# A change to a kernel

A Trainium2 kernel in raw Bass. Each change is traced through the code before it is run; then its result is given, and at the end why.

## The inputs

From the reference program:

~~~python
D_MODEL = 1024
BATCH = 1
SEQ = 1024
DEPTH = 1
MEM_TOKENS = 256
EPS = 1e-6
GLA_HEADS = 4
GLA_DK = 64
GLA_DV = 128
GLA_GATE_RANK = 16
GLA_GATE_NORM = 16.0
GLA_CHUNK = 64
MLA_HEADS = 8
MLA_Q_RANK = 256
MLA_KV_RANK = 128
MLA_NOPE = 64
MLA_ROPE = 32
MLA_QK = MLA_NOPE + MLA_ROPE
MLA_V = 64
ROPE_THETA = 10000.0
Q_BLOCK = 128
XA_HEADS = 4
XA_HEAD_DIM = 128
D_FF = 2816
CONV_W = 3
GLA_QK_W = GLA_HEADS * GLA_DK
GLA_V_W = GLA_HEADS * GLA_DV
MLA_OUT_W = MLA_HEADS * MLA_V
MIX_WIDTH = GLA_V_W + MLA_OUT_W
IN_SPLITS = (GLA_QK_W, GLA_QK_W, GLA_V_W, GLA_GATE_RANK, GLA_V_W, MLA_Q_RANK, MLA_KV_RANK, MLA_ROPE)
IN_WIDTH = int(sum(IN_SPLITS))
IN_SPLIT_POINTS = tuple(int(p) for p in np.cumsum(IN_SPLITS)[:-1])
DEPTH_2 = 2
CHUNK = 64
QBLOCK = 128
MAX_STREAM_OFFSET = 4096
D_SSD = D_MODEL
SSD_HEADDIM = 64
SSD_HEADS = D_SSD // SSD_HEADDIM
SSD_GROUPS = 4
D_STATE = 128
SSD_CONV = 4
SSD_CHUNK = CHUNK
D_CONV = D_MODEL
CONF_KERNEL = 31
DIFF_HEADS = 8
DIFF_DK = 64
def setup_inputs(seed=0):
    out = dict(first_inputs(seed))
    for name, value in second_inputs(seed + 1).items():
        if name != "x":
            out[name + "_2"] = value
    return out
def setup_inputs(seed=0):
    import zlib
    import numpy as np
    out = dict(_drawn_inputs(seed))
    spreads = {}
    factors = {'norm_mix': 2.765,
     'gla_out_norm': 5.186,
     'mla_q_a_norm': 8.0,
     'mla_kv_a_norm': 8.0,
     'mla_q_norm': 8.0,
     'mla_k_norm': 8.0,
     'norm_xa': 8.0,
     'norm_mem': 8.0,
     'xa_q_norm': 8.0,
     'xa_k_norm': 8.0,
     'norm_ffn': 3.36,
     'ffn_conv_b': 5.027,
     'a_conv_b_2': 25.656,
     'a_d_skip_2': 165.812,
     'a_dw_b_2': 6.758,
     'a_ln_w_2': 36.339,
     'a_ln_b_2': 64.0,
     'c_q_norm_w_2': 6.177,
     'c_k_norm_w_2': 5.464,
     'c_lq1_2': 38.576,
     'c_lk1_2': 64.0,
     'c_lq2_2': 2.827,
     'c_lk2_2': 23.245,
     'c_subln_w_2': 189.902,
     'a_norm_w_2': 4.607,
     'a_dt_bias_2': 46.655,
     'a_a_log_2': 27.16,
     'a_ssd_norm_w_2': 41.311}
    for name, (base, spread) in spreads.items():
        noise = np.random.default_rng([zlib.crc32(name.encode()), seed]).standard_normal(out[name].shape)
        drawn = base * np.exp(spread * noise) if base else spread * noise
        out[name] = __import__('jax').numpy.asarray(drawn.astype(out[name].dtype))
    for name, factor in factors.items():
        out[name] = (out[name] * factor).astype(out[name].dtype)
    return out
~~~

## The kernel

This version passes the check below. Parts that the changes do not touch are left out, as marked.

~~~python
from contextlib import ExitStack
import numpy as np
import concourse.bass as bass
from concourse import mybir
ALU = mybir.AluOpType
ACT = mybir.ActivationFunctionType
AX = mybir.AxisListType.X
F32 = mybir.dt.float32
F32R = mybir.dt.float32r
I32 = mybir.dt.int32
U32 = mybir.dt.uint32
P = 128
SEQ = 1024
D = 1024
KD = D // P
TT = SEQ // P
HALF = 512
# ... lines 18 to 21 left out
GLA_HEADS, GLA_DK, GLA_DV, GLA_CHUNK, GLA_NORM = 4, 64, 128, 64, 16.0
MLA_HEADS, MLA_NOPE, MLA_ROPE, MLA_V = 8, 64, 32, 64
MLA_QK = MLA_NOPE + MLA_ROPE
MLA_QR, MLA_KVR = 256, 128
XA_HEADS, XA_HD = 4, 128
# ... lines 27 to 30 left out
DIFF_HEADS, DIFF_DK, DIFF_DV = 8, 64, 128
ROT = DIFF_DK // 4
LAM_INIT = 0.8 - 0.6 * float(np.exp(-0.3))
# ... lines 34 to 37 left out
FFN_PARTS = (8, 7, 7)
# ... lines 39 to 48 left out
COLS, ROWS = {}, {}
# ... lines 50 to 55 left out
    COLS[_name] = _at
# ... lines 57 to 65 left out
class Steps:
    def __init__(self, eng, sem, n=0):
        self.eng, self.sem, self.n, self.base = eng, sem, n, 0
    def __call__(self, ins, wait=True):
# ... lines 70 to 75 left out
    def enter(self, trip, per):
        self.before, self.per, self.base = self.n, per, trip * per
    def leave(self, trips):
        assert self.n - self.before == self.per, (self.n - self.before, self.per)
        self.base, self.n = 0, self.before + self.per * trips
def over_tiles(eng, first, last, body):
# ... lines 82 to 86 left out
    if pairs > 1:
        with eng.Fori(0, pairs) as i:
            body(i * 2 + n, n % 2, i + n // 2)
            body(i * 2 + (n + 1), (n + 1) % 2, i + (n + 1) // 2)
        n += 2 * pairs
# ... lines 92 to 97 stand in the diff
    def load(n, slot, turn):
        if not isinstance(n, int) or n >= 2:
            sp.wait_ge(k.w_split, n * 2 - 2)
        sp.dma_start(k.w_raw[slot][:], k.stream[n]).then_inc(k.w_loaded[slot], 16)
    over_tiles(sp, first, last, load)
def stream_splits(k, pool, first, last):
    three_d = lambda ap: ap.rearrange("p (q c) -> p q c", c=P)
    one = k.ones.unsqueeze(1).broadcast_to([P, KD, P])
# ... lines 106 to 116 left out
def product3(pe, out, w_hi, w_lo, x_hi, x_lo, start, stop):
    pe.matmul(out, w_hi, x_hi, start=start, stop=False)
    pe.matmul(out, w_hi, x_lo, start=False, stop=False)
    return pe.matmul(out, w_lo, x_hi, start=False, stop=stop)
def linear_tile(k, pe, n, slot, turn, x_hi, x_lo, kt, width=SEQ, ready=None):
    pe.wait_ge(k.w_split, n * 2 + 2)
    if not isinstance(n, int) or n >= 2:
        pe.wait_ge(k.acc_free[slot], turn)
    for c in range(0, width, HALF):
        w = min(HALF, width - c)
        for q in range(kt):
            if ready is not None and c == 0:
                pe.wait_ge(ready[0], ready[1] + q + 1)
            mm = product3(pe, k.acc[:, slot, c:c + w], k.w_hi[slot][:, q * P:(q + 1) * P],
                          k.w_lo[slot][:, q * P:(q + 1) * P], x_hi[:, q, c:c + w], x_lo[:, q, c:c + w],
                          q == 0, q == kt - 1)
    mm.then_inc(k.lin_done, 1)
class Norm:
    def __init__(self, k, x, gain, x_hi, x_lo, scratch, rstd, width=SEQ, stats=True, loaded=None):
        self.k, self.x, self.gain, self.x_hi, self.x_lo = k, x, gain, x_hi, x_lo
        self.scratch, self.rstd, self.width, self.stats, self.loaded = scratch, rstd, width, stats, loaded
        self.squared, self.summed, self.total, self.root, self.full, self.hi, self.lo = k.norm_sems
# ... lines 139 to 144 stand in the diff
                act.wait_ge(self.loaded[j], 16)
            if j >= 2:
                act.wait_ge(self.summed, (KD - 1) * self.u + max(1, j - 2))
            act.activation(sq[j % 2], self.x[:, j, :], ACT.Square).then_inc(self.squared, 1)
        act.wait_ge(self.total, self.u + 1)
        act.activation(self.rstd, self.k.aux[:, 0:self.width], ACT.Ln, scale=1.0 / D, bias=self.k.eps[:, 0:1]).then_inc(self.root, 1)
        act.wait_ge(self.root, 2 * self.u + 1)
        act.activation(self.rstd, self.rstd, ACT.Exp, scale=-0.5).then_inc(self.root, 1)
# ... lines 153 to 156 left out
        sq, acc, full = self.scratch[0:2], self.scratch[2], self.scratch[3:5]
# ... lines 158 to 179 left out
def block_projections(k):
    a, b = STREAM["w_in"]
    x_hi, x_lo, projA, projG = k.x_hi, k.x_lo, k.projA, k.projG
    scratch = [projG[:, j, :] for j in (8, 9, 10, 6, 7)]
    norm = Norm(k, k.h, COLS["norm_mix"], x_hi, x_lo, scratch, projG[:, 11, :], loaded=k.x_loaded)
# ... lines 185 to 216 left out
            def silu_gate(n, slot, turn):
                act.wait_ge(k.lin_done, n + 1)
                settle(k, act)
                act.activation(projG[:, n - 4, :], k.acc[:, slot, :], ACT.Silu).then_inc(k.acc_free[slot], 1)
# ... lines 221 to 248 left out
            def evacuate(n, slot, turn):
                dve.wait_ge(k.lin_done, n + 1)
                settle(k, dve)
                dst = projA[:, n, :] if isinstance(n, int) and n < 4 else projG[:, n - 4, :]
                dve.tensor_copy(dst, k.acc[:, slot, :]).then_inc(k.acc_free[slot], 1)
# ... lines 254 to 257 left out
    def __init__(self, k, name, src, x_hi, x_lo, kt, loaded=None):
        self.src, self.x_hi, self.x_lo, self.kt, self.loaded = src, x_hi, x_lo, kt, loaded
        self.hi, self.lo = k.own(f"{name}_hi"), k.own(f"{name}_lo")
        self.ready = (self.lo, 0)
# ... lines 262 to 271 left out
def block_residual(k, name, x_hi, x_lo, kt, split=None, reload=None, store=None):
# ... lines 273 to 321 left out
def block_gla(k):
# ... lines 323 to 333 left out
    square = k.at("gla_square", 138.25, [P, GLA_DV])
    stat = k.at("gla_stat", 138.75, [P, 8])
    NC = SEQ // GLA_CHUNK
    acc = k.acc.rearrange("p s c -> p (s c)")
    aux = k.aux
# ... lines 339 to 343 left out
    with k.nc.Block() as block:
# ... lines 345 to 349 left out
        def _(pe):
            pe.wait_ge(s["gla_loaded"], 48)
            for p in range(2):
# ... lines 353 to 369 left out
                for c in range(NC):
                    lo = GLA_CHUNK * (c % 2)
# ... lines 372 to 409 left out
                    mm.then_inc(s["o_done"], 1)
# ... lines 411 to 416 stand in the diff
                act.wait_ge(s["logits"], p + 1)
                step(act.activation(t1[:], acc[:, 0:SEQ], ACT.Abs, bias=bias))
                step(act.activation(t1[:], t1[:], ACT.Exp, scale=-1.0))
                act.activation(t1[:], t1[:], ACT.Ln, bias=1.0).then_inc(s["log_decay"], 1)
                act.wait_ge(s["v_turned"], p + 1)
                act.activation(v_tok[:].rearrange("p t c -> p (t c)"), aux[:, :], ACT.Copy).then_inc(s["v_copied"], 1)
# ... lines 423 to 428 left out
                for t in range(TT):
                    act.wait_ge(s["o_done"], 8 * p + t + 1)
                    for hh in range(2):
                        step(act.activation(square[:], aux[:, hh * HALF:hh * HALF + P], ACT.Square,
                                            accum_out=stat[:, hh:hh + 1]))
# ... lines 434 to 438 left out
                    act.activation(o_sb[:, t % 2, P:2 * P], aux[:, HALF:HALF + P], ACT.Copy,
                                   scale=stat[:, 5:6]).then_inc(s["o_scaled"], 1)
        @block.vector
        def _(dve):
# ... lines 443 to 447 left out
            for p in range(2):
                q, kk = projG[:, p, :], projG[:, 2 + p, :]
                bias = k.cols[:, COLS["gate_b"] + p:COLS["gate_b"] + p + 1]
# ... lines 451 to 473 left out
                for t in range(TT):
# ... lines 475 to 479 left out
                    if t % 4 == 3:
                        g = t // 4
                        dve.wait_ge(s["o_turned"], 8 * p + t + 1)
                        for hh in range(2):
                            cols = slice(g * HALF, (g + 1) * HALF)
# ... lines 485 to 490 left out
GROUPS = [(t, g) for t in range(TT) for g in groups_of(t)]
FIRST_GROUP = [sum(len(groups_of(u)) for u in range(t)) for t in range(TT + 1)]
NG = len(GROUPS)
def masked_scores(pe, out, q, keys, t, ident, mask):
    for c in range(0, t * P, HALF):
        w = min(HALF, t * P - c)
        pe.matmul(out[:, c:c + w], q, keys[:, c:c + w], start=True, stop=True)
    own = slice(t * P, (t + 1) * P)
    pe.matmul(out[:, own], q, keys[:, own], start=True, stop=False)
    return pe.matmul(out[:, own], ident, mask, start=False, stop=True)
def block_mla(k):
# ... lines 502 to 510 left out
    vt = k.at("mla_v", 96, [P, TT, MLA_V])
    pT = k.at("mla_pT", 98, [P, 2, HALF])
    w_uq = k.at("mla_w_uq", 102, [P, 2, MLA_HEADS * MLA_QK])
    w_ukv = k.at("mla_w_ukv", 108, [P, MLA_HEADS * (MLA_NOPE + MLA_V)])
    square = k.at("mla_square", 112, [P, 3, SEQ])
    k_rot = k.at("mla_k_rot", 124, [P, TT, MLA_ROPE])
    rt = k.at("mla_rt", 125, [P, 4, TT, MLA_ROPE // 2])
    st = k.at("mla_stats", 127, [P, 32, TT])
    acc = k.acc
    aux = k.aux
    scale = MLA_QK ** -0.5
# ... lines 522 to 538 left out
    with k.nc.Block() as block:
# ... lines 540 to 544 left out
        def _(pe):
# ... lines 546 to 556 left out
            def scores(h, t):
# ... lines 558 to 613 left out
        def copy_turned(eng, h, i):
# ... lines 615 to 617 left out
            eng.wait_ge(s["turned"], h * NG + (i + 1))
            if i >= 2:
                eng.wait_ge(s["pv_done"], h * NG + (i - 1))
            src, dst = aux[:, b * HALF:b * HALF + w], pT[:, b, 0:w]
            ins = eng.activation(dst, src, ACT.Copy) if b else eng.tensor_copy(dst, src)
# ... lines 623 to 628 stand in the diff
                act.wait_ge(s["stats_in"], which + 1)
                act.activation(dst, src, ACT.Ln).then_inc(s["chain_act"], 1)
                act.wait_ge(s["chain_act"], which + 1)
                act.activation(dst, dst, ACT.Exp, scale=-0.5).then_inc(s["stats_out"], 1)
            estimate(0, st[:, 8:10, :], st[:, 0:2, :])
            with act.Fori(0, MLA_HEADS) as h:
                for tp in range(4):
# ... lines 636 to 641 left out
                for t in range(TT):
# ... lines 643 to 646 left out
                    act.activation(pr[:, t % 2, 0:n], acc[:, t % 2, 0:n], ACT.Exp, scale=scale, bias=st[:, 24 + t % 2, 0:1],
                                   accum_out=st[:, 26, t:t + 1]).then_inc(s["exped"], 1)
# ... lines 649 to 656 left out
        def _(dve):
            step = Steps(dve, s["chain"])
# ... lines 659 to 677 left out
            dve.tensor_scalar(st[:, 2:4, :], st[:, 2:4, :], 1.0 / MLA_QK, None, ALU.mult).then_inc(s["o_read"], 1)
            dve.wait_ge(s["o_read"], 1)
            n0 = step.n
            PER = 23
# ... lines 682 to 710 left out
                    dve.tensor_scalar(st[:, 24 + t % 2, 0:1], st[:, 28 + t % 2, 0:1], -scale, None, ALU.mult).then_inc(s["maxed"], 1)
# ... lines 712 to 726 left out
                dve.tensor_copy(mix[:, 4 + j, :], acc[:, j % 2, :]).then_inc(s["mixed"], 1)
# ... lines 728 to 731 left out
    norm = Norm(k, mem, COLS["norm_mem"], m_hi, m_lo, [k.mem_scratch[:, i, :] for i in range(5)],
                k.mem_scratch[:, 5, :], width=MEM, loaded=[k.mem_loaded] * KD)
# ... lines 734 to 757 left out
            def evacuate(n, slot, turn):
                dve.wait_ge(k.lin_done, n + 1)
                dst = (kk if n - a < 4 else v)[:, (n - a) % 4, :]
                dve.tensor_copy(dst, k.acc[:, slot, 0:MEM]).then_inc(k.acc_free[slot], 1)
# ... lines 762 to 765 left out
    x_hi, x_lo, kk, v_f = k.x_hi, k.x_lo, k.xk, k.xv_f
    q = k.at("xa_qs", 80, [P, XA_HEADS, SEQ])
    sc = k.at("xa_scratch", 96, [P, 6, SEQ])
    norm = Norm(k, k.h, COLS["norm_xa"], x_hi, x_lo, [sc[:, i, :] for i in range(5)], sc[:, 5, :])
    pr = k.at("xa_p", 96, [P, 2, XA_HEADS * MEM])
    pT = k.at("xa_pT", 104, [P, 2, SEQ])
# ... lines 772 to 776 left out
    st = k.at("xa_st", 136, [P, 32])
    acc, aux = k.acc, k.aux
    scale = XA_HD ** -0.5
# ... lines 780 to 909 left out
                dve.tensor_scalar(st[:, 4 * r:4 * r + 4], st[:, 16:20], -scale, None, ALU.mult).then_inc(s["maxed"], 1)
# ... lines 911 to 915 left out
                dve.tensor_copy(pT[:, r, :], aux[:, 0:SEQ]).then_inc(s["copied"], 1)
# ... lines 917 to 922 left out
    tiles = FFN_PARTS[part]
    first_tile = sum(FFN_PARTS[:part])
    x_hi, x_lo, g_hi, g_lo = k.x_hi, k.x_lo, k.g_hi, k.g_lo
    gate = k.at(f"ffn_gate{part}", 128, [P, SEQ + 2])
    conv = k.at(f"ffn_conv{part}", 132.25, [P, SEQ])
    prod = k.at(f"ffn_prod{part}", 136.25, [P, SEQ])
    norm = None
    if part == 0:
        sc = k.at("ffn_scratch", 64, [P, 6, SEQ])
        norm = Norm(k, k.h, COLS["norm_ffn"], x_hi, x_lo, [sc[:, i, :] for i in range(5)], sc[:, 5, :])
# ... lines 933 to 967 left out
            step = Steps(dve, s["chain"], 2 * first_tile)
# ... lines 969 to 980 left out
                dve.wait_ge(s["silued"], i + (first_tile + 1))
# ... lines 982 to 986 left out
def block_conv_branch(k):
    a, b = STREAM["conf_in"]
    x_hi, x_lo, uc, z = k.x_hi, k.x_lo, k.uc, k.z
# ... lines 990 to 996 left out
    norm = Norm(k, k.h, COLS["a_norm"], x_hi, x_lo, [sc[:, i, :] for i in range(5)], sc[:, 5, :])
# ... lines 998 to 1000 left out
    acc, aux = k.acc, k.aux
    with k.nc.Block() as block:
# ... lines 1003 to 1013 left out
        def _(pe):
            norm.on_tensor(pe)
            def tile(n, slot, turn):
                linear_tile(k, pe, n, slot, turn, x_hi, x_lo, KD,
                            ready=norm.ready if isinstance(n, int) and n == a else None)
# ... lines 1019 to 1031 left out
        def _(act):
            norm.on_scalar(act)
            def gates(j, i, u):
# ... lines 1035 to 1040 left out
                act.sem_inc(k.acc_free[slot], 1)
                slot = (a + 3 * u + 2) % 2
                act.wait_ge(k.lin_done, n + 3)
                settle(k, act)
                act.activation(z[:, j, :], acc[:, slot, :], ACT.Silu).then_inc(k.acc_free[slot], 1)
# ... lines 1046 to 1051 stand in the diff
                act.wait_ge(s["centred"], j + 1)
                if j:
                    act.wait_ge(s["total2"], j)
                act.activation(sq[:], uc[:, j, :], ACT.Square).then_inc(s["squared"], 1)
            act.wait_ge(s["total2"], KD)
            act.activation(rstd[:], aux[:, SEQ:2 * SEQ], ACT.Ln, scale=1.0 / D, bias=k.eps[:, 1:2]).then_inc(s["root"], 1)
            act.wait_ge(s["root"], 1)
            act.activation(rstd[:], rstd[:], ACT.Exp, scale=-0.5).then_inc(s["root"], 1)
            for j in range(KD):
                act.wait_ge(s["scaled"], j + 1)
                act.activation(uc[:, j, :], uc[:, j, :], ACT.Silu, scale=k.cols[:, COLS["ln_w"] + j:COLS["ln_w"] + j + 1],
                               bias=k.cols[:, COLS["ln_b"] + j:COLS["ln_b"] + j + 1]).then_inc(s["silued"], 1)
# ... lines 1064 to 1104 left out
def block_ssd(k):
    a_dt, a = STREAM["dt_in"]
    b = STREAM["ssd_in"][1]
    x_hi, x_lo, y = k.x_hi, k.x_lo, k.y_a
    cv = k.at("ssd_cv", 96, [P, 4, SEQ])
    raw = k.at("ssd_raw", 112, [P, SEQ + 3])
# ... lines 1111 to 1123 left out
    acc, aux = k.acc, k.aux
# ... lines 1125 to 1130 left out
    with k.nc.Block() as block:
# ... lines 1132 to 1138 left out
        def _(pe):
# ... lines 1140 to 1148 left out
            with pe.Fori(0, SSD_GROUPS) as g:
# ... lines 1150 to 1166 left out
                for c in range(TT):
                    cols = slice(c * P, (c + 1) * P)
# ... lines 1169 to 1187 left out
                    for j in range(2):
                        mm = pe.transpose(aux[:, (2 + j) * HALF + (c % 4) * P:(2 + j) * HALF + (c % 4 + 1) * P],
                                          ysb[:, 2 * j:2 * j + 2, :].rearrange("p h c -> p (h c)"), k.ident)
# ... lines 1191 to 1193 left out
                    mm = pe.matmul(aux[:, c:c + HALF], k.ones, cv[:, 0, c:c + HALF], start=True, stop=True)
# ... lines 1195 to 1200 stand in the diff
            act.sem_inc(k.acc_free[a_dt % 2], 1)
            act.activation(a_neg[:], k.rows[:, ROWS["a_log"]:ROWS["a_log"] + 16], ACT.Exp).then_inc(s["dt_act"], 1)
# ... lines 1203 to 1205 left out
            act.activation(w2, w2, ACT.Exp, scale=-1.0).then_inc(s["dt_act"], 1)
# ... lines 1207 to 1213 left out
            with act.Fori(0, SSD_GROUPS) as g:
                for i in range(4):
# ... lines 1216 to 1220 left out
                    act.sem_inc(k.acc_free[slot], 1)
                    act.wait_ge(s["conved"], g * 4 + (i + 1))
                    act.activation(cv[:, i, :], cv[:, i, :], ACT.Silu).then_inc(s["silued"], 1)
                for j in range(2):
                    slot = (a + 4 + j) % 2
                    act.wait_ge(k.lin_done, g * 6 + (a + 5 + j))
                    settle(k, act)
# ... lines 1228 to 1233 stand in the diff
                    act.wait_ge(s["dec_ready"], g * TT + (c + 1))
                    act.activation(dec[:], dec[:], ACT.Exp).then_inc(s["exped"], 1)
                for j in range(2):
                    settle(k, act)
                    act.wait_ge(s["mult"], g * 4 + (3 + j))
                    act.activation(cv[:, j, :], y[:, g * 2 + j, :], ACT.Square).then_inc(s["sq_done"], 1)
# ... lines 1240 to 1244 left out
        def _(dve):
# ... lines 1246 to 1273 left out
            PER = 4 * 3 + TT * 4 + (TT - 2)
# ... lines 1275 to 1303 left out
                    dve.tensor_tensor(dec[:], dec[:], cbm[:].unsqueeze(1).broadcast_to([P, 4, P]), ALU.mult).then_inc(s["mixed"], 1)
# ... lines 1305 to 1329 left out
                            dve.tensor_tensor(yy, yy, aux[:, (2 + j) * HALF:(3 + j) * HALF], ALU.mult).then_inc(s["mult"], 1)
# ... lines 1331 to 1340 left out
def block_diff(k):
    a, b = STREAM["odd_in"]
    x_hi, x_lo, o = k.x_hi, k.x_lo, k.o_diff
    raw = k.at("diff_raw", 96, [P, 3, SEQ])
    qn = k.at("diff_qn", 108, [P, SEQ])
    kn = k.at("diff_kn", 112, [P, SEQ])
    vt = k.at("diff_v", 116, [P, TT, P])
    e = k.at("diff_e", 120, [P, 2, SEQ])
# ... lines 1349 to 1368 stand in the diff
        def _(sp):
# ... lines 1370 to 1372 left out
            stream_splits(k, pool, a, b)
# ... lines 1374 to 1387 stand in the diff
                pe.wait_ge(s["weighed"], h * TT + (t + 1))
# ... lines 1389 to 1395 stand in the diff
                bb = i % 2
                pe.wait_ge((s["pt0"], s["pt1"])[bb], h * (NG // 2) + (i // 2 + 1))
# ... lines 1398 to 1431 stand in the diff
                            t = 2 * tp + u
                            mm = pe.transpose(acc[:, j, t * P:(t + 1) * P], zt[:, u, j * P:(j + 1) * P], k.ident)
# ... lines 1434 to 1453 stand in the diff
            w = len(g) * P
# ... lines 1455 to 1461 stand in the diff
        def _(act):
            norm.on_scalar(act)
            act.wait_ge(s["lam_steps"], 2)
# ... lines 1465 to 1515 stand in the diff
            lq, lk = (k.rows[:, ROWS[r]:ROWS[r] + 2 * DIFF_DK] for r in ("lq1", "lk1"))
            dve.tensor_tensor(lam[:, 0:2 * DIFF_DK], lq, lk, ALU.mult).then_inc(s["lam_steps"], 1)
            dve.wait_ge(s["lam_steps"], 1)
            dve.tensor_reduce(lam[:, 2 * DIFF_DK:2 * DIFF_DK + 2], lam[:, 0:2 * DIFF_DK].rearrange("p (m c) -> p m c", m=2), AX, ALU.add).then_inc(s["lam_steps"], 1)
            dve.wait_ge(s["lam_act"], 1)
            dve.tensor_tensor(neg_lam, lam[:, 2 * DIFF_DK + 3:2 * DIFF_DK + 4], lam[:, 2 * DIFF_DK + 2:2 * DIFF_DK + 3], ALU.subtract).then_inc(s["lam_steps"], 1)
            dve.wait_ge(s["lam_steps"], 3)
            dve.tensor_scalar(neg_lam, neg_lam, -LAM_INIT, None, ALU.add).then_inc(s["lam_steps"], 1)
            for n, ins in enumerate((
# ... lines 1525 to 1528 left out
                    lambda: dve.tensor_scalar(c_eps, c_lam, c_lam, EPS, ALU.mult, ALU.mult))):
                dve.wait_ge(s["lam_steps"], 4 + n)
                ins().then_inc(s["lam_steps"], 1)
            dve.wait_ge(s["lam_steps"], 9)
# ... lines 1533 to 1539 stand in the diff
                z8 = zf.rearrange("p (g c) -> p g c", c=DIFF_DK)
                z4 = zf.rearrange("p (u g c) -> p u g c", u=2, g=4)
                for tp in range(4):
                    dve.wait_ge(s["z_copied"], h * 4 + (tp + 1))
                    step(dve.tensor_tensor(sq[:].rearrange("p u c -> p (u c)"), zf, zf, ALU.mult))
                    step(dve.tensor_reduce(st[:, 16:24], sq[:].rearrange("p u (g c) -> p (u g) c", c=DIFF_DK), AX, ALU.add))
                    dve.tensor_scalar(st[:, 0:8], st[:, 16:24], 1.0 / DIFF_DK, EPS, ALU.mult, ALU.add).then_inc(s["ss_in"], 1)
# ... lines 1547 to 1557 left out
                    dve.wait_ge(s["ss_out"], h * 4 + (tp + 1))
                    newton_rsqrt(step, st[:, 8:16], st[:, 0:8], st[:, 24:32])
                    dve.tensor_tensor(z8, z8, st[:, 8:16].unsqueeze(2).broadcast_to([P, 8, DIFF_DK]), ALU.mult).then_inc(s["z_ready"], 1)
# ... lines 1561 to 1586 stand in the diff
                    dve.wait_ge(s["exped"], h * 16 + 2 * (t + 1))
                    step(dve.reciprocal(st[:, 46:48], st[:, 42:44]))
# ... lines 1589 to 1591 left out
                    dve.scalar_tensor_tensor(e[:, 0, 0:n], e[:, 1, 0:n], st[:, 49:50], e[:, 0, 0:n], ALU.mult, ALU.add).then_inc(s["weighed"], 1)
                    if t + 1 < TT:
                        tile_max(t + 1)
                    if t:
                        read_out(t - 1)
# ... lines 1597 to 1612 stand in the diff
class Kernel:
    pass
# ... lines 1615 to 1631 left out
        k.acc = whole.enter_context(nc.psum_tensor("acc", [P, 2, SEQ], F32))
        k.aux = whole.enter_context(nc.psum_tensor("aux", [P, 4 * HALF], F32))
        k.h = sbuf("h", [P, KD, SEQ])
        k.w_raw = [sbuf(f"w_raw{i}", [P, KD * P]) for i in (0, 1)]
        k.w_hi = [sbuf(f"w_hi{i}", [P, KD * P], F32R) for i in (0, 1)]
        k.w_lo = [sbuf(f"w_lo{i}", [P, KD * P], F32R) for i in (0, 1)]
        k.cols = sbuf("cols", [P, N_COLS])
        k.rows = sbuf("rows", [P, N_ROWS])
        k.mats = sbuf("mats", [P, 5 * P])
        k.ident, k.ones, k.upto, k.causal, k.blocked = (k.mats[:, i * P:(i + 1) * P] for i in range(5))
# ... lines 1642 to 1647 left out
        def at(name, kib, shape, dt=F32):
            return nc.alloc_sbuf_tensor_at(name, shape, dt, offset=arena + int(kib * 1024))
        k.at = at
        k.w_loaded = [k.sem(f"w_loaded{i}") for i in (0, 1)]
        k.w_split, k.lin_done = k.sem("w_split"), k.sem("lin_done")
        k.acc_free = [k.sem(f"acc_free{i}") for i in (0, 1)]
# ... lines 1654 to 1659 left out
        k.x_hi, k.x_lo = at("x1_hi", 0, [P, KD, SEQ], F32R), at("x1_lo", 32, [P, KD, SEQ], F32R)
# ... lines 1661 to 1677 left out
        k.x_hi, k.x_lo = at("x2_hi", 0, [P, KD, SEQ], F32R), at("x2_lo", 32, [P, KD, SEQ], F32R)
# ... lines 1679 to 1681 left out
        k.x_hi, k.x_lo = at("x3_hi", 0, [P, KD, SEQ], F32R), at("x3_lo", 32, [P, KD, SEQ], F32R)
        for part, tiles in enumerate(FFN_PARTS):
# ... lines 1684 to 1687 left out
        k.x_hi, k.x_lo = at("x4_hi", 0, [P, KD, SEQ], F32R), at("x4_lo", 32, [P, KD, SEQ], F32R)
# ... lines 1689 to 1700 left out
        k.x_hi, k.x_lo = at("x5_hi", 0, [P, KD, SEQ], F32R), at("x5_lo", 32, [P, KD, SEQ], F32R)
# ... lines 1702 to 1715 left out
def lay_out(i):
# ... lines 1717 to 1722 left out
    tiles = [weight_tiles(np.concatenate([cq, ckv, small, q, kk, v, og], axis=1)), weight_tiles(i["w_out"][0]),
             weight_tiles(xkv), weight_tiles(i["xa_w_q"][0]), weight_tiles(i["xa_w_o"][0])]
    gate, up = weight_tiles(i["ffn_w_gate"][0]), weight_tiles(i["ffn_w_up"][0])
# ... lines 1726 to 1733 left out
    tiles += [np.stack(three, axis=1).reshape(24, P, KD * P), weight_tiles(np.concatenate([dt, z(D, P - 16)], axis=1))]
    xt, zt = weight_tiles(xbc), weight_tiles(za)
    order = [n for g in range(SSD_GROUPS) for n in (2 * g, 2 * g + 1, 8 + g, 12 + g)]
    tiles += [np.concatenate([xt[order[4 * g:4 * g + 4]], zt[2 * g:2 * g + 2]]) for g in range(SSD_GROUPS)]
# ... lines 1738 to 1744 stand in the diff
    taps = lambda w: w.reshape(w.shape[0], -1, P).transpose(2, 1, 0)
    cols = [col(i[n]) for n in ("norm_mix", "norm_xa", "norm_mem", "norm_ffn", "a_norm_w_2", "c_norm_w_2", "gla_gate_b",
                                "gla_out_norm", "mla_q_a_norm", "mla_kv_a_norm", "xa_q_norm", "xa_k_norm", "ffn_conv_b")]
    cols += [taps(i["ffn_conv_w"][0]).reshape(P, -1), taps(i["a_conv_w_2"][0])[:, order].reshape(P, -1),
             col(i["a_conv_b_2"])[:, order], taps(i["a_dw_w_2"][0]).reshape(P, -1)]
    cols += [col(i[n]) for n in ("a_dw_b_2", "a_ln_w_2", "a_ln_b_2", "a_ssd_norm_w_2", "c_subln_w_2")]
# ... lines 1751 to 1756 left out
    before = r[:, None] <= r[None, :]
# ... lines 1758 to 1761 left out
    turned = lambda p: np.asarray(p).reshape(TT, P).T
# ... lines 1763 to 1779 left out
~~~

## The check

Each version is built for the chip and then run in the instruction-level simulator with its race detector on. The run must end, and the outputs must be finite and agree with the reference within bounds. A version can fail by a data race, a semaphore race, a deadlock, NaN or inf, wrong values, a read of memory that it has not written, or a refusal by the build. The simulator fills memory that was never written with NaN and refuses most reads of bytes that still belong to an earlier tile.

## Change 1, to the kernel above

~~~diff
--- before.py
+++ after.py
@@ -92,6 +92,8 @@
     while n < last:
         body(n, n % 2, n // 2)
         n += 1
+def load_log_exp(act):
+    act.preload_act_table_set("natural_log_exp_and_others")
 def settle(k, eng):
     eng.wait_ge(k.eps_set, 2)
 def stream_loads(k, sp, first, last):
@@ -139,6 +141,7 @@
         self.u, k.norms = k.norms, k.norms + 1
         self.ready = (self.lo, KD * self.u)
     def on_scalar(self, act):
+        load_log_exp(act)
         sq, full = self.scratch[0:2], self.scratch[3:5]
         for j in range(KD):
             if self.loaded is not None:
@@ -411,6 +414,7 @@
                 turn(TT - 1)
         @block.scalar
         def _(act):
+            load_log_exp(act)
             step = Steps(act, s["gla_act"])
             for p in range(2):
                 bias = k.cols[:, COLS["gate_b"] + p:COLS["gate_b"] + p + 1]
@@ -623,6 +627,7 @@
             ins.then_inc((s["pt0"], s["pt1"])[b], 1)
         @block.scalar
         def _(act):
+            load_log_exp(act)
             for q in range(3):
                 act.activation(square[:, q, :], projA[:, q, :], ACT.Square).then_inc(s["squares"], 1)
             def estimate(which, src, dst):
@@ -1046,6 +1051,7 @@
             with act.Fori(0, KD // 2) as i:
                 gates(i * 2, i, 0)
                 gates(i * 2 + 1, i, 1)
+            load_log_exp(act)
             act.wait_ge(s["total"], 1)
             act.activation(mu[:], aux[:, 0:SEQ], ACT.Copy, scale=1.0 / D).then_inc(s["mean"], 1)
             for j in range(KD):
@@ -1195,6 +1201,7 @@
                 mm.then_inc(s["gtotal"], 1)
         @block.scalar
         def _(act):
+            load_log_exp(act)
             act.wait_ge(k.lin_done, a_dt + 1)
             act.activation(cv[0:16, 0, :], acc[0:16, a_dt % 2, :], ACT.Copy).then_inc(s["dt_out"], 1)
             act.wait_ge(s["dt_out"], 1)
@@ -1228,6 +1235,7 @@
                     act.activation(y[:, g * 2 + j, :], acc[:, slot, :], ACT.Silu).then_inc(s["z_done"], 1)
                     act.wait_ge(s["z_done"], g * 2 + (j + 1))
                     act.sem_inc(k.acc_free[slot], 1)
+                load_log_exp(act)
                 act.wait_ge(s["turned"], g * 3 + 2)
                 act.activation(btok[:].rearrange("p t c -> p (t c)"), aux[:, SEQ:2 * SEQ], ACT.Copy).then_inc(s["bcopied"], 1)
                 for c in range(TT):
@@ -1349,20 +1357,24 @@
     zt = k.at("diff_z", 128, [P, 2, 256])
     sq = k.at("diff_sq", 130, [P, 2, 256])
     pT = k.at("diff_pT", 132, [P, 2, HALF])
-    osb = k.at("diff_osb", 136, [P, 2, P])
-    rt = k.at("diff_rt", 137, [P, 4, 2, 32])
-    st = k.at("diff_st", 138, [P, 96])
-    osq = k.at("diff_osq", 138.5, [P, P])
+    osb = k.at("diff_osb", 136, [P, TT, P])
+    rt = k.at("diff_rt", 140, [P, 4, 2, 32])
+    st = k.at("diff_st", 141, [P, 96])
+    osq = k.at("diff_osq", 141.5, [P, P])
     sc = k.at("diff_scratch", 96, [P, 6, SEQ])
-    lam = k.at("diff_lam", 139, [P, 2 * DIFF_DK + 8])
+    lam = k.at("diff_lam", 142, [P, 2 * DIFF_DK + 8])
     norm = Norm(k, k.h, COLS["c_norm"], x_hi, x_lo, [sc[:, i, :] for i in range(5)], sc[:, 5, :])
     acc, aux = k.acc, k.aux
     scale = DIFF_DK ** -0.5
-    names = ("lam_steps lam_act copied gate_done v_turned v_copied z_turned z_copied chain act_chain ss_in ss_out z_ready qk_turned qn_ready kn_ready "
+    names = ("lam_steps lam_act copied half_done silued v_turned v_copied z_turned z_copied chain act_chain ss_in ss_out z_ready qk_turned qn_ready kn_ready "
              "scores maxed exped weighed turned pt0 pt1 pv_done o_read ostat oscaled o_turned mixed init").split()
     s = {n: k.own(f"d_{n}") for n in names}
     cosT, sinT = k.rope[3], k.rope[2]
     gains = k.rows[:, ROWS["diff_qk"]:ROWS["diff_qk"] + 256]
+    streamed, turned = aux[:, 0:HALF], aux[:, HALF:3 * HALF]
+    turned_bank = (aux[:, HALF:2 * HALF], aux[:, 2 * HALF:3 * HALF])
+    weighed = aux[:, 3 * HALF:3 * HALF + P]
+    V, GATE, Q, K = range(4)
     neg_lam, c_lam, c_eps = (lam[:, 2 * DIFF_DK + i:2 * DIFF_DK + i + 1] for i in (4, 5, 6))
     with k.nc.Block() as block:
         @block.sync
@@ -1374,14 +1386,26 @@
         @block.tensor
         def _(pe):
             norm.on_tensor(pe)
-            pe.wait_ge(norm.lo, norm.ready[1] + KD)
+            def half(h, i, c, ready=None):
+                n = h * 4 + (a + i)
+                slot = (a + i) % 2
+                if c == 0:
+                    pe.wait_ge(k.w_split, n * 2 + 2)
+                if ready is None:
+                    pe.wait_ge(s["copied"], h * 8 + (2 * i + c))
+                cols = slice(c * HALF, (c + 1) * HALF)
+                for q in range(KD):
+                    if ready is not None:
+                        pe.wait_ge(ready[0], ready[1] + q + 1)
+                    mm = product3(pe, streamed, k.w_hi[slot][:, q * P:(q + 1) * P], k.w_lo[slot][:, q * P:(q + 1) * P],
+                                  x_hi[:, q, cols], x_lo[:, q, cols], q == 0, q == KD - 1)
+                mm.then_inc(k.lin_done if c else s["half_done"], 1)
             def scores(h, t):
-                if t:
-                    pe.wait_ge(s["exped"], h * 16 + 2 * t)
                 for m in range(2):
+                    if t:
+                        pe.wait_ge(s["exped"], h * 16 + (2 * t - 1 + m))
                     r = slice(64 * m, 64 * m + 64)
-                    mm = masked_scores(pe, acc[:, m], qn[r, t * P:(t + 1) * P], kn[r], t, k.ident, k.blocked)
-                mm.then_inc(s["scores"], 1)
+                    masked_scores(pe, acc[:, m], qn[r, t * P:(t + 1) * P], kn[r], t, k.ident, k.blocked).then_inc(s["scores"], 1)
             def turn(h, i):
                 t, g = GROUPS[i]
                 bb = i % 2
@@ -1389,7 +1413,7 @@
                 if i >= 2:
                     pe.wait_ge((s["pt0"], s["pt1"])[bb], h * (NG // 2) + i // 2)
                 for j, kb in enumerate(g):
-                    mm = pe.transpose(aux[:, bb * HALF + j * P:bb * HALF + (j + 1) * P], e[:, 0, kb * P:(kb + 1) * P], k.ident)
+                    mm = pe.transpose(turned_bank[bb][:, j * P:(j + 1) * P], e[:, 0, kb * P:(kb + 1) * P], k.ident)
                 mm.then_inc(s["turned"], 1)
             def weigh(h, i):
                 t, g = GROUPS[i]
@@ -1398,34 +1422,31 @@
                 if g[0] == 0 and t:
                     pe.wait_ge(s["o_read"], h * TT + t)
                 for j, kb in enumerate(g):
-                    mm = pe.matmul(aux[:, 2 * HALF:2 * HALF + P], pT[:, bb, j * P:(j + 1) * P], vt[:, kb, :], start=kb == 0, stop=kb == t)
+                    mm = pe.matmul(weighed, pT[:, bb, j * P:(j + 1) * P], vt[:, kb, :], start=kb == 0, stop=kb == t)
                 mm.then_inc(s["pv_done"], 1)
-            def back(h, t):
-                pe.wait_ge(s["oscaled"], h * TT + (t + 1))
-                if t == 4:
-                    pe.wait_ge(s["mixed"], h * 2 + 1)
-                pe.transpose(aux[:, 3 * HALF + (t % 4) * P:3 * HALF + (t % 4 + 1) * P], osb[:, t % 2, :], k.ident).then_inc(s["o_turned"], 1)
-            with pe.Fori(0, DIFF_HEADS) as h:
-                for i in range(4):
-                    linear_tile(k, pe, h * 4 + (a + i), (a + i) % 2, h * 2 + (a + i) // 2, x_hi, x_lo, KD)
-                pe.wait_ge(s["copied"], h * 3 + 3)
+            def stage(h, more):
+                pe.wait_ge(s["copied"], h * 8 + 8)
                 pe.wait_ge(s["init"], h + 1)
                 for t in range(TT):
-                    mm = pe.transpose(aux[:, SEQ + t * P:SEQ + (t + 1) * P], raw[:, 2, t * P:(t + 1) * P], k.ident)
+                    mm = pe.transpose(turned[:, t * P:(t + 1) * P], raw[:, 2, t * P:(t + 1) * P], k.ident)
                 mm.then_inc(s["v_turned"], 1)
-                pe.wait_ge(s["gate_done"], h + 1)
+                if more:
+                    half(h + 1, V, 0)
+                pe.wait_ge(s["v_copied"], h + 1)
                 def tokens_first(tp):
                     if tp >= 2:
                         pe.wait_ge(s["z_copied"], h * 4 + (tp - 1))
                     for u in range(2):
                         for j in range(2):
-                            at = (tp % 2) * HALF + u * 256 + j * P
-                            mm = pe.transpose(aux[:, at:at + P], raw[:, j, (2 * tp + u) * P:(2 * tp + u + 1) * P], k.ident)
+                            at = u * 256 + j * P
+                            mm = pe.transpose(turned_bank[tp % 2][:, at:at + P], raw[:, j, (2 * tp + u) * P:(2 * tp + u + 1) * P], k.ident)
                     mm.then_inc(s["z_turned"], 1)
                 tokens_first(0)
                 for tp in range(4):
                     if tp < 3:
                         tokens_first(tp + 1)
+                    if more:
+                        half(h + 1, *((V, 1), (GATE, 0), (GATE, 1), (Q, 0))[tp])
                     pe.wait_ge(s["z_ready"], h * 4 + (tp + 1))
                     for j in range(2):
                         for u in range(2):
@@ -1434,20 +1455,32 @@
                     mm.then_inc(s["qk_turned"], 1)
                 pe.wait_ge(s["qn_ready"], h + 1)
                 pe.wait_ge(s["kn_ready"], h + 1)
-                pe.wait_ge(s["v_copied"], h + 1)
+            def attention(h, more):
                 scores(h, 0)
                 for t in range(TT):
                     if t + 1 < TT:
                         scores(h, t + 1)
+                    if more and t in (1, 4):
+                        half(h + 1, *((Q, 1) if t == 1 else (K, 0)))
                     for i in range(FIRST_GROUP[t], FIRST_GROUP[t + 1]):
                         turn(h, i)
                         if i:
                             weigh(h, i - 1)
-                    if t >= 2:
-                        back(h, t - 2)
                 weigh(h, NG - 1)
-                back(h, TT - 2)
-                back(h, TT - 1)
+                if more:
+                    half(h + 1, K, 1)
+                pe.wait_ge(s["oscaled"], h + 1)
+                for t in range(TT):
+                    mm = pe.transpose(turned[:, t * P:(t + 1) * P], osb[:, t, :], k.ident)
+                mm.then_inc(s["o_turned"], 1)
+            for i in range(4):
+                for c in range(2):
+                    half(0, i, c, norm.ready if (i, c) == (0, 0) else None)
+            with pe.Fori(0, DIFF_HEADS - 1) as h:
+                stage(h, True)
+                attention(h, True)
+            stage(DIFF_HEADS - 1, False)
+            attention(DIFF_HEADS - 1, False)
         def copy_turned(eng, h, i):
             t, g = GROUPS[i]
             bb = i % 2
@@ -1455,7 +1488,7 @@
             eng.wait_ge(s["turned"], h * NG + (i + 1))
             if i >= 2:
                 eng.wait_ge(s["pv_done"], h * NG + (i - 1))
-            src, dst = aux[:, bb * HALF:bb * HALF + w], pT[:, bb, 0:w]
+            src, dst = turned_bank[bb][:, 0:w], pT[:, bb, 0:w]
             ins = eng.activation(dst, src, ACT.Copy) if bb else eng.tensor_copy(dst, src)
             ins.then_inc((s["pt0"], s["pt1"])[bb], 1)
         @block.scalar
@@ -1465,51 +1498,87 @@
             act.activation(lam[:, 2 * DIFF_DK + 2:2 * DIFF_DK + 4], lam[:, 2 * DIFF_DK:2 * DIFF_DK + 2], ACT.Exp).then_inc(s["lam_act"], 1)
             act.wait_ge(s["init"], 1)
             step = Steps(act, s["act_chain"])
-            with act.Fori(0, DIFF_HEADS) as h:
-                step.enter(h, 4 + 2 * TT)
-                for i in range(4):
-                    slot = (a + i) % 2
-                    act.wait_ge(k.lin_done, h * 4 + (a + i + 1))
-                    if i < 3:
-                        act.activation(raw[:, i, :], acc[:, slot, :], ACT.Copy).then_inc(s["copied"], 1)
-                        act.wait_ge(s["copied"], h * 3 + (i + 1))
-                    else:
-                        settle(k, act)
-                        act.activation(o[:, h, :], acc[:, slot, :], ACT.Silu).then_inc(s["gate_done"], 1)
-                        act.wait_ge(s["gate_done"], h + 1)
-                    act.sem_inc(k.acc_free[slot], 1)
+            def evacuate(h, i, c, first=False):
+                n = h * 4 + (a + i)
+                cols = slice(c * HALF, (c + 1) * HALF)
+                if not first:
+                    if i == V:
+                        act.wait_ge(s["v_turned"], h)
+                    elif i != GATE:
+                        act.wait_ge(s["z_turned"], h * 4)
+                if c:
+                    act.wait_ge(k.lin_done, n + 1)
+                else:
+                    act.wait_ge(s["half_done"], h * 4 + (i + 1))
+                if i == GATE:
+                    settle(k, act)
+                    dst = o[:, h, cols]
+                else:
+                    dst = raw[:, (i - Q) % 3, cols]
+                act.activation(dst, streamed, ACT.Copy).then_inc(s["copied"], 1)
+                if c:
+                    act.wait_ge(s["copied"], h * 8 + (2 * i + 2))
+                    act.sem_inc(k.acc_free[(a + i) % 2], 1)
+            def silu_gate(h):
+                settle(k, act)
+                act.activation(o[:, h, :], o[:, h, :], ACT.Silu).then_inc(s["silued"], 1)
+                load_log_exp(act)
+            def stage(h, more):
                 act.wait_ge(s["v_turned"], h + 1)
-                act.activation(vt[:].rearrange("p t c -> p (t c)"), aux[:, SEQ:2 * SEQ], ACT.Copy).then_inc(s["v_copied"], 1)
+                act.activation(vt[:].rearrange("p t c -> p (t c)"), turned, ACT.Copy).then_inc(s["v_copied"], 1)
+                if more:
+                    evacuate(h + 1, V, 0)
                 for tp in range(4):
                     act.wait_ge(s["z_turned"], h * 4 + (tp + 1))
                     if tp:
                         act.wait_ge(s["qk_turned"], h * 4 + tp)
-                    act.activation(zt[:].rearrange("p u c -> p (u c)"), aux[:, (tp % 2) * HALF:(tp % 2 + 1) * HALF], ACT.Copy).then_inc(s["z_copied"], 1)
+                    act.activation(zt[:].rearrange("p u c -> p (u c)"), turned_bank[tp % 2], ACT.Copy).then_inc(s["z_copied"], 1)
                     act.wait_ge(s["ss_in"], h * 4 + (tp + 1))
                     step(act.activation(st[:, 8:16], st[:, 0:8], ACT.Ln))
                     act.activation(st[:, 8:16], st[:, 8:16], ACT.Exp, scale=-0.5).then_inc(s["ss_out"], 1)
+                    if more:
+                        evacuate(h + 1, *((V, 1), (GATE, 0), (GATE, 1), (Q, 0))[tp])
                 act.wait_ge(s["qk_turned"], h * 4 + 4)
                 act.activation(qn[:], acc[:, 0, :], ACT.Copy).then_inc(s["qn_ready"], 1)
-                def finish(t):
+                if more:
+                    silu_gate(h + 1)
+            def attention(h, more):
+                def square(t):
                     act.wait_ge(s["o_read"], h * TT + (t + 1))
-                    step(act.activation(osq[:], osb[:, t % 2, :], ACT.Square, accum_out=st[:, 56:57]))
-                    step(act.activation(st[:, 57:58], st[:, 56:57], ACT.Ln, scale=1.0 / DIFF_DV, bias=c_eps))
-                    act.activation(st[:, 58 + t % 2:59 + t % 2], st[:, 57:58], ACT.Exp, scale=-0.5).then_inc(s["ostat"], 1)
+                    step(act.activation(osq[:], osb[:, t, :], ACT.Square, accum_out=st[:, 56 + t:57 + t]))
                 for t in range(TT):
-                    act.wait_ge(s["maxed"], h * TT + (t + 1))
-                    if t:
-                        act.wait_ge(s["turned"], h * NG + FIRST_GROUP[t])
                     n = (t + 1) * P
                     for m in range(2):
+                        act.wait_ge(s["maxed"], h * 16 + (2 * t + m + 1))
+                        if t and m == 0:
+                            act.wait_ge(s["turned"], h * NG + FIRST_GROUP[t])
                         act.activation(e[:, m, 0:n], acc[:, m, 0:n], ACT.Exp, scale=scale, bias=st[:, 40 + m:41 + m],
                                        accum_out=st[:, 42 + m:43 + m]).then_inc(s["exped"], 1)
+                    if more and t in (1, 4):
+                        evacuate(h + 1, *((Q, 1) if t == 1 else (K, 0)))
                     for i in range(FIRST_GROUP[t], FIRST_GROUP[t + 1]):
                         if i % 2:
                             copy_turned(act, h, i)
                     if t:
-                        finish(t - 1)
-                finish(TT - 1)
-                step.leave(DIFF_HEADS)
+                        square(t - 1)
+                square(TT - 1)
+                step(act.activation(st[:, 64:72], st[:, 56:64], ACT.Ln, scale=1.0 / DIFF_DV, bias=c_eps))
+                act.activation(st[:, 64:72], st[:, 64:72], ACT.Exp, scale=-0.5).then_inc(s["ostat"], 1)
+                if more:
+                    evacuate(h + 1, K, 1)
+            for i in range(4):
+                for c in range(2):
+                    evacuate(0, i, c, first=True)
+            act.wait_ge(s["copied"], 2 * GATE + 2)
+            silu_gate(0)
+            STEPS = 4 + TT + 1
+            with act.Fori(0, DIFF_HEADS - 1) as h:
+                step.enter(h, STEPS)
+                stage(h, True)
+                attention(h, True)
+                step.leave(DIFF_HEADS - 1)
+            stage(DIFF_HEADS - 1, False)
+            attention(DIFF_HEADS - 1, False)
         @block.vector
         def _(dve):
             norm.on_vector(dve)
@@ -1533,7 +1602,7 @@
             dve.wait_ge(norm.lo, norm.ready[1] + KD)
             dve.sem_inc(s["init"], 1)
             step = Steps(dve, s["chain"])
-            PER = 4 * 13 + 5 * TT
+            PER = 4 * 13 + 6 * TT
             with dve.Fori(0, DIFF_HEADS) as h:
                 step.enter(h, PER)
                 zf = zt[:].rearrange("p u c -> p (u c)")
@@ -1561,26 +1630,15 @@
                     dve.wait_ge(s["z_ready"], h * 4 + (tp + 1))
                 dve.wait_ge(s["qk_turned"], h * 4 + 4)
                 dve.tensor_copy(kn[:], acc[:, 1, :]).then_inc(s["kn_ready"], 1)
-                def finish(t):
-                    dve.wait_ge(s["ostat"], h * TT + (t + 1))
-                    dve.tensor_scalar(osb[:, t % 2, :], osb[:, t % 2, :], st[:, 58 + t % 2:59 + t % 2], 1.0 - LAM_INIT, ALU.mult, ALU.mult).then_inc(s["oscaled"], 1)
-                def gate(t):
-                    if t % 4 == 3:
-                        q = t // 4
-                        dve.wait_ge(s["o_turned"], h * TT + (t + 1))
-                        oo = o[:, h, q * HALF:(q + 1) * HALF]
-                        dve.scalar_tensor_tensor(oo, aux[:, 3 * HALF:4 * HALF], k.cols[:, COLS["subln"]:COLS["subln"] + 1], oo,
-                                                 ALU.mult, ALU.mult).then_inc(s["mixed"], 1)
                 def tile_max(t):
                     n = (t + 1) * P
-                    dve.wait_ge(s["scores"], h * TT + (t + 1))
-                    step(dve.tensor_reduce(st[:, 44:46], acc[:, :, 0:n], AX, ALU.max))
-                    dve.tensor_scalar(st[:, 40:42], st[:, 44:46], -scale, None, ALU.mult).then_inc(s["maxed"], 1)
+                    for m in range(2):
+                        dve.wait_ge(s["scores"], h * 16 + (2 * t + m + 1))
+                        step(dve.tensor_reduce(st[:, 44 + m:45 + m], acc[:, m, 0:n], AX, ALU.max))
+                        dve.tensor_scalar(st[:, 40 + m:41 + m], st[:, 44 + m:45 + m], -scale, None, ALU.mult).then_inc(s["maxed"], 1)
                 def read_out(t):
                     dve.wait_ge(s["pv_done"], h * NG + FIRST_GROUP[t + 1])
-                    if t >= 2:
-                        dve.wait_ge(s["o_turned"], h * TT + (t - 1))
-                    dve.tensor_scalar(osb[:, t % 2, :], aux[:, 2 * HALF:2 * HALF + P], st[:, 50 + t % 2:51 + t % 2], None, ALU.mult).then_inc(s["o_read"], 1)
+                    dve.tensor_scalar(osb[:, t, :], weighed, st[:, 50 + t % 2:51 + t % 2], None, ALU.mult).then_inc(s["o_read"], 1)
                 tile_max(0)
                 for t in range(TT):
                     n = (t + 1) * P
@@ -1597,16 +1655,16 @@
                     for i in range(FIRST_GROUP[t], FIRST_GROUP[t + 1]):
                         if i % 2 == 0:
                             copy_turned(dve, h, i)
-                    if t >= 2:
-                        finish(t - 2)
-                    if t >= 3:
-                        gate(t - 3)
                 read_out(TT - 1)
-                finish(TT - 2)
-                finish(TT - 1)
-                gate(TT - 1)
-                dve.wait_ge(s["mixed"], h * 2 + 2)
-                dve.wait_ge(s["o_turned"], h * TT + TT)
+                dve.wait_ge(s["ostat"], h + 1)
+                dve.wait_ge(s["o_read"], h * TT + TT)
+                dve.scalar_tensor_tensor(osb[:], osb[:], 1.0 - LAM_INIT, st[:, 64:72].unsqueeze(2).broadcast_to([P, TT, P]),
+                                         ALU.mult, ALU.mult).then_inc(s["oscaled"], 1)
+                dve.wait_ge(s["o_turned"], h + 1)
+                dve.wait_ge(s["silued"], h + 1)
+                dve.scalar_tensor_tensor(o[:, h, :], turned, k.cols[:, COLS["subln"]:COLS["subln"] + 1], o[:, h, :],
+                                         ALU.mult, ALU.mult).then_inc(s["mixed"], 1)
+                dve.wait_ge(s["mixed"], h + 1)
                 dve.sem_inc(s["init"], 1)
                 step.leave(DIFF_HEADS)
     k.release()
@@ -1738,7 +1796,7 @@
     wo = i["a_w_out_2"][0]
     tiles += [weight_tiles(wo[:D]), weight_tiles(wo[D:])]
     cw = weight_tiles(i["c_w_in_2"][0])
-    tiles += [cw[[h, 8 + h, 16 + h, 24 + h]] for h in range(DIFF_HEADS)]
+    tiles += [cw[[16 + h, 24 + h, h, 8 + h]] for h in range(DIFF_HEADS)]
     tiles += [weight_tiles(i["c_w_out_2"][0])]
     stream = np.concatenate(tiles)
     assert stream.shape[0] == N_STREAM
~~~

### Trace

1. Hunks in order.
 - `load_log_exp` is defined and called in Norm, GLA, MLA, conv and SSD scalar streams. It touches only the activation table.
 - `block_diff` layout: `osb` grows to `[P, TT, P]`; `rt`, `st`, `osq`, `lam` move up. `gate_done` goes; `half_done`, `silued` arrive. `aux` is named as `streamed` (bank 0), `turned` (banks 1, 2) and `weighed` (bank 3).
 - PE: `half` replaces `linear_tile`, and the projections of head h+1 are interleaved in `stage` and `attention`. `scores` signals per m; `back` becomes eight transposes at the end.
 - Act: `evacuate` moves halves from `streamed` to `raw` or `o`; `silu_gate`, `square` and one Ln/Exp per head.
 - DVE: `tile_max` per m, `PER` becomes `4 * 13 + 6 * TT`, one scaling and one gating per head.
 - Weights: tile order becomes `[16 + h, 24 + h, h, 8 + h]`, that is v, gate, q, k.

2. Table preloads: does any added load change a value? Per the Trainium skill on ScalarE, a function absent from the active set gives wrong data, and a load is normally placed before each activation that needs one. The set holds exp and ln, and the cheap functions sit in every set as filler. Silu keeps its own load. Nothing wrong appears in these hunks.

3. Space, in KiB. `osb` 136 to 140; `rt` is 4·2·32·4 = 1024 B, 140 to 141; `st` is 384 B from 141; `osq` 141.5 to 142; `lam` is 136·4 = 544 B from 142, ending at 142.53. No overlap among them. The arena's end is in left-out lines, so the total cannot be formed.

4. Step counts. Act: `STEPS = 4 + TT + 1` = 13; four Ln steps in `stage`, eight Squares, one Ln. It agrees. DVE: `tile_max` now has two counted steps per t instead of one, so 5·TT becomes 6·TT. It agrees too.

5. PSUM handover of bank 0. `half(0,0,0)` waits `norm.lo`, which follows the Ln that reads `aux[:, 0:width]` through `root`. The next half waits `copied >= 1`, and so on: `half(h,i,c)` waits `h * 8 + (2 * i + c)`, the number of halves already evacuated. For h=1, V, 0 that is 8, all of head 0. Each evacuation waits `half_done` or `lin_done`. Bank 0 is ordered.

6. Scores. For t=1, m=0 the wait is exped ≥ 1, m=1 is exped ≥ 2; the Exps of t=0 are counts 1 and 2. At t=7 they are 13 and 14. DVE waits scores `2t + m + 1`. Each `acc` half is released by its own reader. This closes.

7. Where does each projection land? The line is `dst = raw[:, (i - Q) % 3, cols]`, with `V, GATE, Q, K = range(4)`, so Q is 2.
 - Q: i=2, 0 % 3 = 0, `raw[:, 0]`.
 - K: i=3, 1 % 3 = 1, `raw[:, 1]`.
 - V: i=0, −2 % 3 = 1 in Python, `raw[:, 1]`.
 - GATE goes to `o`.
 So V and K share slot 1, and no evacuation writes slot 2.

8. Who reads slot 2? In `stage`: `pe.transpose(turned[...], raw[:, 2, t * P:(t + 1) * P], k.ident)`, intended as V. `raw` is only written by `evacuate` in the printed lines; the removed code wrote `raw[:, i, :]` for i in 0..2, which filled slot 2. Now, under the name `diff_raw`, nothing printed writes it.

9. What do those bytes hold? `raw` sits at 96, slot 2 at 104 to 108. `diff_scratch` also sits at 96, `[P, 6, SEQ]`, and its slot 2 is 104 to 108 as well: it is `scratch[2]`, named `acc` in the Norm vector code. The bytes are therefore not untouched NaN; they belong to the norm's scratch tile. The first PE transpose of head 0 reads them after `copied >= 8` and `init >= 1`. Those waits are satisfiable, so the read is reached on every schedule. The check refuses most reads of bytes that still belong to an earlier tile.

10. Does the shared slot 1 cause more? In head 0, act writes V halves first, then K halves over them, in queue order with waits on `copied`; V is lost. Then, in `stage(0, True)`: PE issues `half(1, V, 0)`, waits `v_copied >= 1`, then `tokens_first(0)` reads `raw[:, 0:2, 0:256]`. Act increments `v_copied`, then `evacuate(1, V, 0)` waits `v_turned >= 1` and `half_done >= 5`, and writes `raw[:, 1, 0:512]`. No wait ties this write to `z_turned`: the `z_turned` wait is only for Q and K. So the write of slot 1 and PE's read of K are unordered, a data race in head 0. It comes after the v transposes of step 8.

11. Remaining places. `osb` of head h+1: DVE itself ends each head after `o_turned >= h + 1`. `turned` is reused for the next v after `init >= h + 2` is signalled by DVE past `mixed`. The gating operand `o[:, h, :]` waits `silued >= h + 1`. `silu_gate(h+1)` follows both gate halves, and act's wait on `copied` in the c=1 branch covers them. The final `stage(7, False)` uses `step` with base 0 after `leave(7)`, and its count 91 onward is consistent. No deadlock appears.

12. Weighing. The single faulty index `% 3` sends V to slot 1. Met first, on every schedule, is the PE's read of `raw[:, 2]`, bytes that hold only `diff_scratch` data. After it comes the race on `raw[:, 1]`, and last the wrong values from stale v. The forecast is a refused read of another tile's data; should that read slip through, the race would be next.

Verdict before the run: it reads memory that it has not written, or goes out of bounds (chance of passing: 2 in 100).

### Result

The version failed with a data race.

~~~text
RaceCondition: Single-core race (core 0)
WRITE(diff_raw_10525) without proper synchronization with prior op READ(diff_raw_10525) which is PE instruction #10333, but this WRITE is only synchronized with PE instructions through #10331.
Prior Instruction I-10897 :  PE Matmult out=[dt.float32@aux_set+640:[[2048, 128], [1, 128]]] in=[dt.float32@mats_set:[[640, 128], [1, 128]], dt.float32@diff_raw_10525_set+1024:[[3072, 128], [1, 128]]] start_tensor_calc=True stop_tensor_calc=True is_transpose=True tile_size=(128, 128) tile_position=(0, 0) 
Current Instruction I-11728 : ACT Activation wait:S[d_half_done]>=R[Activation_tmp_11725] out=[dt.float32@diff_raw_10525_set+1024:[[3072, 128], [1, 512]]] in=[dt.float32@aux_set:[[2048, 128], [1, 512]], 0, 1, 0] func=ActivationFunctionType.Copy  update:S[d_copied]++1
~~~

## Trying a fix

Step 10 found it: I-11728 is `evacuate(h + 1, V, 0)`, waiting on `half_done` and writing `raw` at +1024, slot 1. I-10897 is `tokens_first(0)` reading K there into `aux` +640. V needs slot 2, K slot 1; modulus 4 supplies that, and no extra wait is needed.

~~~diff
--- before.py
+++ after.py
@@ -1515,5 +1515,5 @@
                     dst = o[:, h, cols]
                 else:
-                    dst = raw[:, (i - Q) % 3, cols]
+                    dst = raw[:, (i - Q) % 4, cols]
                 act.activation(dst, streamed, ACT.Copy).then_inc(s["copied"], 1)
                 if c:
~~~

With modulus 4, Q, K and V land in slots 0, 1 and 2, and GATE never takes that branch. The `v_turned` wait then guards the slot V overwrites, and `z_turned` guards Q and K. Slot 2 was `diff_scratch`, but `init` puts the first write after the norm. No count or space total moves. The remaining risk is a fault in later heads or left-out lines that the early stop hid; passing is likely. Chance of passing: 88 in 100.

The patched version passed the check.

The run confirms that the patched version passes race detection and the comparison with the reference; it was not run on a chip. The patch cures the fault by giving V the slot that `stage` transposes it from, without another wait. It gives up no overlap and no part of the change. Norm's table preload and the other hunks are not proven one by one, since no run tested them alone.

## Why change 1 failed

`(i - Q) % 3` sends V to slot 1, which also holds K. A wait orders a write after a read only if what it waits for comes after that read. The write of V's first half waits on `v_turned`, which the transposes of slot 2 increment, and on `half_done`, which `half(h + 1, V, 0)` increments. PE issues both before `tokens_first(0)` reads K, so neither wait covers that read.

Before the change `raw[:, i, :]` gave each value its own slot, and PE began the next head's projections only after all of the current head's transposes.

A chip would be harmed: the code lets ACT overwrite K while PE reads it, since the Trainium skill says engines synchronize only through semaphores. The v transposes would also read bytes that are not V. Not run.

The trace in hindsight. Steps 7, 8 and 10 were right. Step 9 went wrong, and step 12 ranked on it. Step 9 took "The check refuses most reads of bytes that still belong to an earlier tile" to apply to `raw[:, 2]`. `raw` and `sc` are both made by `k.at` at offset 96, and `at` calls `nc.alloc_sbuf_tensor_at`, so the program itself overlays the two names on fixed bytes. Those bytes still belong to `diff_scratch`, but the check refuses most such reads, not all, and this one, by PE transposes, was not refused. Step 9 had itself found that norm scratch, not unwritten NaN, lies there.

The run shows that the read of `raw[:, 2]` was not refused: the reported write waits on `v_turned`, which the transposes of `raw[:, 2]` increment, so that read went through and the race was the first fault reported. In the patched version V's evacuation writes slot 2 and only K's writes slot 1.

To carry over. When a projection for the next head is interleaved with the current one, compute the slot index for every value, and check that each writer's wait covers the last reader of that very slot. The check refuses most stale reads through a new name, but not all: here the PE transposes of such bytes went through, so look at which instruction reads before ranking such a read first.
